# Start-up reordering: per-channel vector constants built later, first-half norm steps regrouped, gate weights loaded half by half

A Trainium2 kernel in Tile, reviewed for correctness before it was run.

## The reference

~~~python
import math
import jax, jax.numpy as jnp
from jax import lax
import numpy as np
D_MODEL = 1024
BATCH = 1
SEQ = 1024
DEPTH = 1
RWKV_WIDTH = D_MODEL // 2
RWKV_HEAD = 64
RWKV_HEADS = RWKV_WIDTH // RWKV_HEAD
DECAY_RANK = 64
AAA_RANK = 64
GATE_RANK = 128
RWKV_SPLITS = (RWKV_WIDTH, 2 * RWKV_WIDTH, 3 * RWKV_WIDTH,
               3 * RWKV_WIDTH + DECAY_RANK, 3 * RWKV_WIDTH + DECAY_RANK + AAA_RANK)
N_RWKV_COLS = 3 * RWKV_WIDTH + DECAY_RANK + AAA_RANK + GATE_RANK
LNX_EPS = 64e-5
S5_WIDTH = D_MODEL // 2
S5_GROUP = 16
S5_GROUPS = S5_WIDTH // S5_GROUP
S5_STATE = 64
STEP_MIN = 1e-3
STEP_MAX = 1e-1
N_IN_COLS = N_RWKV_COLS + S5_WIDTH + 2 * D_MODEL
D_FF = 256 * ((8 * D_MODEL // 3 + 255) // 256)
CONV_WIDTH = 3
NORM_EPS = 1e-6
kernel_name = 'hybrid_rwkv7_s5_gated_merge_convffn'
def rms_norm(x, g):
    xf = x.astype(jnp.float32)
    y = xf * lax.rsqrt(jnp.mean(xf * xf, axis=-1, keepdims=True) + NORM_EPS)
    return y.astype(x.dtype) * g
def token_shift(p, mu):
    prev = jnp.pad(p, ((0, 0), (1, 0), (0, 0)))[:, :-1]
    return p + (prev - p) * mu
def wkv7_scan(r, decay, k, v, a_vec, b_vec):
    bsz, _, nh, n = r.shape
    def step(S, inp):
        r_t, w_t, k_t, v_t, a_t, b_t = inp
        sa = jnp.einsum('bhij,bhj->bhi', S, a_t)
        S = (S * w_t[:, :, None, :] + sa[..., None] * b_t[:, :, None, :]
             + v_t[..., None] * k_t[:, :, None, :])
        return S, jnp.einsum('bhij,bhj->bhi', S, r_t)
    xs = tuple(jnp.moveaxis(t, 1, 0) for t in (r, decay, k, v, a_vec, b_vec))
    S0 = jnp.zeros((bsz, nh, n, n), jnp.float32)
    _, ys = lax.scan(step, S0, xs)
    return jnp.moveaxis(ys, 0, 1)
def rwkv7_branch(p, mu, w0, w2, a0, a2, g2, k_k, k_a, r_k, lnx_w, lnx_b):
    dtype = p.dtype
    f32 = jnp.float32
    bsz, L, _ = p.shape
    p = token_shift(p.astype(f32), mu.astype(f32))
    r, k, v, wd, ad, gd = jnp.split(p, RWKV_SPLITS, axis=-1)
    w = -jax.nn.softplus(-(w0 + jnp.tanh(wd) @ w2)) - 0.5
    decay = jnp.exp(-jnp.exp(w))
    a = jax.nn.sigmoid(a0 + ad @ a2)
    g = jax.nn.sigmoid(gd) @ g2
    hs = (bsz, L, RWKV_HEADS, RWKV_HEAD)
    kk = (k * k_k).reshape(hs)
    kk = kk / jnp.maximum(jnp.linalg.norm(kk, axis=-1, keepdims=True), 1e-12)
    k = k * (1.0 + (a - 1.0) * k_a)
    rh, kh, vh = r.reshape(hs), k.reshape(hs), v.reshape(hs)
    ah = a.reshape(hs)
    y = wkv7_scan(rh, decay.reshape(hs), kh, vh, -kk, kk * ah)
    mean = jnp.mean(y, axis=-1, keepdims=True)
    var = jnp.mean(jnp.square(y - mean), axis=-1, keepdims=True)
    y = ((y - mean) * lax.rsqrt(var + LNX_EPS)).reshape(bsz, L, RWKV_WIDTH) * lnx_w + lnx_b
    bonus = jnp.sum(rh * kh * r_k, axis=-1, keepdims=True) * vh
    y = (y + bonus.reshape(bsz, L, RWKV_WIDTH)) * g
    return y.astype(dtype)
def s5_combine(left, right):
    a_i, b_i = left
    a_j, b_j = right
    return a_j * a_i, a_j * b_i + b_j
def s5_branch(u, a_re, a_im, b_re, b_im, c_re, c_im, d, log_step, w_glu, b_glu):
    f32 = jnp.float32
    bsz, L, _ = u.shape
    lam = lax.complex(a_re.astype(f32), a_im.astype(f32))
    dt = jnp.exp(log_step.astype(f32))[:, None]
    a_bar = jnp.exp(lam * dt)
    b_bar = ((a_bar - 1.0) / lam)[..., None] * lax.complex(b_re.astype(f32), b_im.astype(f32))
    c = lax.complex(c_re.astype(f32), c_im.astype(f32))
    ug = u.astype(f32).reshape(bsz, L, S5_GROUPS, S5_GROUP)
    bu = jnp.einsum('gpc,blgc->blgp', b_bar, ug.astype(jnp.complex64))
    a_elems = jnp.broadcast_to(a_bar, (1, L, S5_GROUPS, S5_STATE))
    _, states = lax.associative_scan(s5_combine, (a_elems, bu), axis=1)
    y = jnp.real(jnp.einsum('gcp,blgp->blgc', c, states)) + d.astype(f32).reshape(S5_GROUPS, S5_GROUP) * ug
    y = jax.nn.gelu(y.reshape(bsz, L, S5_WIDTH)).astype(u.dtype)
    return y * jax.nn.sigmoid(y @ w_glu + b_glu)
def conv_ffn(h, w_up, conv_w, conv_b, w_down):
    L = h.shape[1]
    z = h @ w_up
    zp = jnp.pad(z, ((0, 0), (CONV_WIDTH - 1, 0), (0, 0)))
    z = conv_b + sum(conv_w[j] * zp[:, j:j + L] for j in range(CONV_WIDTH))
    gate, val = jnp.split(z, 2, axis=-1)
    return (jax.nn.gelu(gate) * val) @ w_down
def setup_inputs(seed: int = 0) -> dict:
    key = jax.random.key(seed)
    ks = jax.random.split(key, 40)
    f32 = jnp.float32
    Ld, W, G, P, C, F = DEPTH, RWKV_WIDTH, S5_GROUPS, S5_STATE, S5_GROUP, D_FF
    def nrm(k, shape, scale):
        return jax.random.normal(k, shape, f32) * scale
    def gain(k, shape):
        return 1.0 + 0.05 * jax.random.normal(k, shape, f32)
    n = jnp.arange(P, dtype=f32)
    return {
        'x': nrm(ks[0], (BATCH, SEQ, D_MODEL), 1.0),
        'norm_mix_pre': gain(ks[1], (Ld, D_MODEL)),
        'norm_mix_post': gain(ks[2], (Ld, D_MODEL)),
        'norm_ffn_pre': gain(ks[3], (Ld, D_MODEL)),
        'norm_ffn_post': gain(ks[4], (Ld, D_MODEL)),
        'w_in': nrm(ks[5], (Ld, D_MODEL, N_IN_COLS), D_MODEL ** -0.5),
        'b_gate': nrm(ks[6], (Ld, 2 * D_MODEL), 0.02),
        'rwkv_shift_mu': jax.random.uniform(ks[7], (Ld, N_RWKV_COLS), f32, 0.0, 1.0),
        'rwkv_w0': jax.random.uniform(ks[8], (Ld, W), f32, -6.0, -1.0),
        'rwkv_w2': nrm(ks[9], (Ld, DECAY_RANK, W), 0.1 * DECAY_RANK ** -0.5),
        'rwkv_a0': nrm(ks[10], (Ld, W), 0.1),
        'rwkv_a2': nrm(ks[11], (Ld, AAA_RANK, W), 0.1 * AAA_RANK ** -0.5),
        'rwkv_g2': nrm(ks[12], (Ld, GATE_RANK, W), GATE_RANK ** -0.5),
        'rwkv_k_k': 0.85 + 0.05 * jax.random.normal(ks[13], (Ld, W), f32),
        'rwkv_k_a': gain(ks[14], (Ld, W)),
        'rwkv_r_k': nrm(ks[15], (Ld, RWKV_HEADS, RWKV_HEAD), 0.3),
        'rwkv_lnx_w': gain(ks[16], (Ld, W)),
        'rwkv_lnx_b': nrm(ks[17], (Ld, W), 0.02),
        's5_a_re': -0.5 + 0.01 * jax.random.normal(ks[18], (Ld, G, P), f32),
        's5_a_im': math.pi * n + 0.01 * jax.random.normal(ks[19], (Ld, G, P), f32),
        's5_b_re': nrm(ks[20], (Ld, G, P, C), (2 * C) ** -0.5),
        's5_b_im': nrm(ks[21], (Ld, G, P, C), (2 * C) ** -0.5),
        's5_c_re': nrm(ks[22], (Ld, G, C, P), P ** -0.5),
        's5_c_im': nrm(ks[23], (Ld, G, C, P), P ** -0.5),
        's5_d': nrm(ks[24], (Ld, S5_WIDTH), 1.0),
        's5_log_step': jax.random.uniform(ks[25], (Ld, G), f32, math.log(STEP_MIN), math.log(STEP_MAX)),
        's5_w_glu': nrm(ks[26], (Ld, S5_WIDTH, S5_WIDTH), S5_WIDTH ** -0.5),
        's5_b_glu': nrm(ks[27], (Ld, S5_WIDTH), 0.02),
        'w_branch_rwkv': nrm(ks[28], (Ld, W, D_MODEL), W ** -0.5),
        'w_branch_s5': nrm(ks[29], (Ld, S5_WIDTH, D_MODEL), S5_WIDTH ** -0.5),
        'w_out': nrm(ks[30], (Ld, D_MODEL, D_MODEL), D_MODEL ** -0.5),
        'ffn_w_up': nrm(ks[31], (Ld, D_MODEL, 2 * F), D_MODEL ** -0.5),
        'ffn_conv_w': nrm(ks[32], (Ld, CONV_WIDTH, 2 * F), CONV_WIDTH ** -0.5),
        'ffn_conv_b': nrm(ks[33], (Ld, 2 * F), 0.02),
        'ffn_w_down': nrm(ks[34], (Ld, F, D_MODEL), F ** -0.5),
    }
def reference(x, norm_mix_pre, norm_mix_post, norm_ffn_pre, norm_ffn_post, w_in, b_gate,
              rwkv_shift_mu, rwkv_w0, rwkv_w2, rwkv_a0, rwkv_a2, rwkv_g2, rwkv_k_k, rwkv_k_a,
              rwkv_r_k, rwkv_lnx_w, rwkv_lnx_b, s5_a_re, s5_a_im, s5_b_re, s5_b_im, s5_c_re,
              s5_c_im, s5_d, s5_log_step, s5_w_glu, s5_b_glu, w_branch_rwkv, w_branch_s5, w_out,
              ffn_w_up, ffn_conv_w, ffn_conv_b, ffn_w_down):
    for l in range(DEPTH):
        h = rms_norm(x, norm_mix_pre[l])
        proj = h @ w_in[l]
        p_rwkv = proj[..., :N_RWKV_COLS]
        u_s5 = proj[..., N_RWKV_COLS:N_RWKV_COLS + S5_WIDTH]
        gates = jax.nn.sigmoid(proj[..., N_RWKV_COLS + S5_WIDTH:] + b_gate[l])
        g_rwkv, g_s5 = jnp.split(gates, 2, axis=-1)
        o_rwkv = rwkv7_branch(p_rwkv, rwkv_shift_mu[l], rwkv_w0[l], rwkv_w2[l], rwkv_a0[l],
                              rwkv_a2[l], rwkv_g2[l], rwkv_k_k[l], rwkv_k_a[l], rwkv_r_k[l],
                              rwkv_lnx_w[l], rwkv_lnx_b[l]) @ w_branch_rwkv[l]
        o_s5 = s5_branch(u_s5, s5_a_re[l], s5_a_im[l], s5_b_re[l], s5_b_im[l], s5_c_re[l],
                         s5_c_im[l], s5_d[l], s5_log_step[l], s5_w_glu[l], s5_b_glu[l]) @ w_branch_s5[l]
        mixed = (g_rwkv * o_rwkv + g_s5 * o_s5) @ w_out[l]
        x = x + rms_norm(mixed, norm_mix_post[l])
        h = rms_norm(x, norm_ffn_pre[l])
        f = conv_ffn(h, ffn_w_up[l], ffn_conv_w[l], ffn_conv_b[l], ffn_w_down[l])
        x = x + rms_norm(f, norm_ffn_post[l])
    return x
_drawn_inputs = setup_inputs
def setup_inputs(seed=0):
    import zlib
    import numpy as np
    out = dict(_drawn_inputs(seed))
    spreads = {}
    factors = {'b_gate': 8.0,
     'rwkv_w2': 8.0,
     'rwkv_lnx_b': 4.523,
     's5_a_re': 200.0,
     's5_b_glu': 8.0,
     'ffn_conv_b': 3.498,
     's5_a_im': 34.624,
     's5_b_re': 47.568,
     's5_b_im': 47.296,
     's5_c_re': 47.68,
     's5_c_im': 47.44,
     's5_log_step': 37.888}
    for name, (base, spread) in spreads.items():
        noise = np.random.default_rng([zlib.crc32(name.encode()), seed]).standard_normal(out[name].shape)
        drawn = base * np.exp(spread * noise) if base else spread * noise
        out[name] = __import__('jax').numpy.asarray(drawn.astype(out[name].dtype))
    for name, factor in factors.items():
        out[name] = (out[name] * factor).astype(out[name].dtype)
    return out
~~~

## The kernel before

This version passed the check below.

Parts that the change does not touch are left out, as marked.

~~~python
import math
from contextlib import ExitStack
import numpy as np
import concourse.bass as bass
import concourse.tile as tile
from concourse import mybir
F32 = mybir.dt.float32
F32R = mybir.dt.float32r
I32 = mybir.dt.int32
AF = mybir.ActivationFunctionType
ALU = mybir.AluOpType
AX = mybir.AxisListType
PSUM = bass.MemoryType.PSUM
DRAM = bass.MemoryType.DRAM
D = 1024
T = 1024
NK = D // 128
NH = 8
HD = 64
FT = 22
CDEC = math.exp(-0.5)
MAGIC = 1.5 * 2.0 ** 23
TWO_PI = 2.0 * math.pi
HS = (slice(0, 64), slice(64, 128))
SIN_SCALE = 6.2831845
VEC = {}
# ... lines 27 to 33 left out
NVEC = _o
CST = {}
# ... lines 36 to 40 left out
NCST = _o
# ... lines 42 to 60 left out
class Kern:
# ... lines 62 to 72 left out
    def t4(self, shape):
        return self.s5p.tile(list(shape), F32, tag="T4", name=self.nm("t4"), bufs=NT4)
    def t2(self, dt=F32, shape=(128, 512)):
        return self.work.tile(list(shape), dt, tag="T2", name=self.nm("t2"))
    def ev(self, shape=(128, 512)):
        return self.evp.tile(list(shape), F32, tag="ev", name=self.nm("ev"))
    def mmp(self):
        return self.ps.tile([128, 1024], F32, tag="mm", name=self.nm("mm"), bufs=2)
    def gmp(self):
# ... lines 82 to 84 left out
        return self.ps.tile([128, 512], F32, tag="gm", name=self.nm("gm"), bufs=self.ngm)
    def rp(self, shape=(128, 512)):
        return self.ps.tile(list(shape), F32, tag="rp", name=self.nm("rp"), bufs=2)
    def chp(self, par=None):
        tag = "ch" if par is None else f"ch{par}"
        return self.ps.tile([128, 512], F32, tag=tag, name=self.nm("ch"), bufs=2)
    def chk(self, bufs=2):
        return self.psx.tile([128, 1024], F32, tag="chk", name=self.nm("chk"), bufs=bufs)
    def chb(self):
        return self.psx.tile([128, 512], F32, tag="chb", name=self.nm("chb"), bufs=2)
    def vec(self, name, i):
        o, _ = VEC[name]
        return self.vecs[:, o + i:o + i + 1]
    def cst(self, name):
        o, n = CST[name]
        return self.csts[:, o:o + n]
    def rsqrt(self, x, n, tag):
        nc = self.nc
        V = nc.vector
        y = self.small.tile([128, n], F32, tag=tag + "y", name=self.nm("rsy"), bufs=2)
        h = self.small.tile([128, n], F32, tag=tag + "h", name=self.nm("rsh"), bufs=2)
# ... lines 106 to 113 left out
    def load_w(self, *srcs):
        nc = self.nc
        wh, wl = [], []
        with self.tc.high_priority(HPW):
            for src in srcs:
                for o in range(0, src.shape[1], 512):
                    n = min(512, src.shape[1] - o)
                    h = self.wp.tile([128, 512], F32R, tag="wh", name=self.nm("wh"), bufs=NWH)
                    l = self.wp.tile([128, 512], F32R, tag="wl", name=self.nm("wl"), bufs=NWL)
                    f = self.wp.tile([128, 512], F32, tag="wf", name=self.nm("wf"), bufs=NWF)
# ... lines 124 to 155 left out
    def drive(self, lanes):
        lanes = [[prio, gen, 0.0] for prio, gen in lanes]
        while lanes:
            for lane in lanes:
# ... lines 160 to 162 left out
                if ready() if callable(ready) else ready <= self.now:
                    with self.tc.high_priority(prio):
                        r = next(gen, None)
                    if r is None:
# ... lines 167 to 177 left out
    def background(self):
        while self.fill and not self.pause:
            with self.tc.high_priority(self.fill_prio):
                c = next(self.fill[0], None)
            if c is not None:
# ... lines 183 to 196 left out
    def hsplit(self, x, k, hp, half=False, eng=None):
        hi = hp.tile([128, 512], F32R, tag=f"hh{k}", name=self.nm("hh"), bufs=1)
        lo = hp.tile([128, 512], F32R, tag=f"hl{k}", name=self.nm("hl"), bufs=1)
# ... lines 200 to 205 left out
    def tm(self):
        return self.nrt.tile([128, 512], F32, tag="Tm", name=self.nm("tm"), bufs=NTM)
    def tx(self):
        return self.nrm.tile([128, 512], F32, tag="Tx", name=self.nm("tx"), bufs=NTX)
    def square_into(self, acc, x):
        sq = self.tm()
        self.nc.scalar.activation(sq, x, AF.Square)
        if acc is not None:
            self.nc.vector.tensor_tensor(sq, sq, acc, ALU.add)
        return sq
    def rstd(self, ss, eps, scale):
        v = self.small.tile([128, 4], F32, tag="rv", name=self.nm("rv"), bufs=2)
        self.nc.vector.tensor_scalar(v, ss[:, :4], scale, eps, ALU.mult, ALU.add)
        return self.rsqrt(v, 4, "nr")
    def spread(self, bc, y):
        for tb in range(4):
            self.nc.tensor.matmul(bc[:, tb * 128:(tb + 1) * 128], y[:, tb:tb + 1].to_broadcast([128, 128]),
                                  self.cst("ident"), start=tb == 0, stop=True, skip_group_check=True)
    def setup(self):
        nc = self.nc
        self.vecs = self.const.tile([128, NVEC], F32, name="vecs")
        self.csts = self.const.tile([128, NCST], F32, name="csts")
        nc.gpsimd.dma_start(self.csts[:, 0:128], self.a["cst"][:, 0:128])
        o, n = VEC["g_mix_pre"]
        nc.scalar.dma_start(self.vecs[:, o:o + n], self.a["vec"][:, o:o + n])
        for x, y in ((0, o), (o + n, NVEC)):
            if y > x:
                nc.gpsimd.dma_start(self.vecs[:, x:y], self.a["vec"][:, x:y])
        self.ones1 = self.const.tile([128, 1], F32, name="ones1")
        nc.gpsimd.memset(self.ones1, 1.0)
        self.last = self.const.tile([128, 14], F32, name="last")
        self.edge = self.const.tile([128, 4 * FT], F32, name="edge")
        self.hpi = self.const.tile([128, 1], F32, name="hpi")
        nc.gpsimd.memset(self.hpi, math.pi / 2)
        o, n = VEC["mu"]
        self.mu1 = self.const.tile([128, n], F32, name="mu1")
        nc.vector.tensor_scalar(self.mu1, self.vecs[:, o:o + n], -1.0, 1.0, ALU.mult, ALU.add)
        self.hb = {}
        for name in ("b_gate", "w0", "a0", "b_glu"):
            o, n = VEC[name]
            t = self.const.tile([128, n], F32, name="hb_" + name)
            nc.vector.tensor_scalar(t, self.vecs[:, o:o + n], 0.5, None, ALU.mult)
            self.hb[name] = t
        o, n = VEC["k_a"]
        self.ka_h = self.const.tile([128, n], F32, name="ka_h")
        self.ka_1 = self.const.tile([128, n], F32, name="ka_1")
        nc.vector.tensor_scalar(self.ka_h, self.vecs[:, o:o + n], 0.5, None, ALU.mult)
        nc.vector.tensor_scalar(self.ka_1, self.vecs[:, o:o + n], -0.5, 1.0, ALU.mult, ALU.add)
    def s5_setup(self):
        nc, V = self.nc, self.nc.vector
        c = self.s5c
        a = self.a
        self.s5 = s = {}
        with self.tc.tile_pool(reuse_waits="tile", name="s5tmp", bufs=1) as pool:
            def sm(n=32, dt=F32):
                return pool.tile([128, n], dt, name=self.nm("sm"))
            lr, li, ls = sm(), sm(), sm()
            nc.scalar.dma_start(ls, a["s5_ls"])
            nc.scalar.dma_start(lr, a["s5_a"][0])
            nc.scalar.dma_start(li, a["s5_a"][1])
            def behind(op):
                if self.splits:
                    self.tc.add_manual_dep(op.ins, self.splits[-1][1].ins.name, ORDER)
            def ts(x, s1, s2, o0, o1=None, out=None, n=32):
                y = out if out is not None else sm(n)
                if o1 is None:
                    behind(V.tensor_scalar(y, x, s1, None, o0))
                else:
                    behind(V.tensor_scalar(y, x, s1, s2, o0, o1))
                return y
            def tt(x, y, op, n=32):
                z = sm(n)
                behind(V.tensor_tensor(z, x, y, op))
                return z
            def stt(x, sc, y, o0, o1):
                z = sm()
                behind(V.scalar_tensor_tensor(z, x, sc, y, o0, o1))
                return z
            def rnd(x, sc):
# ... lines 285 to 318 left out
            PI_ = 3.1415925
            def sincos(x):
# ... lines 321 to 323 left out
                if self.splits:
                    self.tc.add_manual_dep(op.ins, self.last_wh.ins.name, ORDER)
                op = nc.scalar.activation(ab, x, AF.Abs)
                if self.splits:
                    self.tc.add_manual_dep(op.ins, self.last_wh.ins.name, ORDER)
# ... lines 329 to 343 left out
            s["fh"] = c.tile([128, 32], F32, name="s5fh")
            s["fl"] = c.tile([128, 32], F32, name="s5fl")
# ... lines 346 to 373 left out
            def halves(top, bot, name):
                y = c.tile([128, 32], F32, name=name)
# ... lines 376 to 384 left out
            s["rho"] = c.tile([128, 32], F32, name="s5rho")
            V.tensor_tensor(s["rho"], r4, r4, ALU.mult)
            ar = c.tile([128, 9, 32], F32, name="s5ar")
            ai = c.tile([128, 9, 32], F32, name="s5ai")
# ... lines 389 to 392 left out
            for w in (1, 2, 4):
# ... lines 394 to 396 left out
                t1 = pool.tile([128, w, 32], F32, name=self.nm("pw"))
                t2 = pool.tile([128, w, 32], F32, name=self.nm("pw"))
# ... lines 399 to 401 left out
                t1 = pool.tile([128, w, 32], F32, name=self.nm("pw"))
                t2 = pool.tile([128, w, 32], F32, name=self.nm("pw"))
# ... lines 404 to 407 left out
            q1 = c.tile([128, 9, 32], F32, name="s5q1")
            q2 = c.tile([128, 9, 32], F32, name="s5q2")
# ... lines 410 to 414 left out
            s["d"] = c.tile([16, 32], F32, name="s5d")
            nc.sync.dma_start(s["d"], a["s5_d"])
    def s5_load(self, b):
        g8 = slice(b * 8, b * 8 + 8)
        self.s5w[b] = []
        for n, j in (("s5_b", 0), ("s5_b", 1), ("s5_c", 0), ("s5_c", 1)):
            t = self.s5c.tile([128, 8, 16], F32, tag=f"{n}{j}", name=self.nm(n), bufs=2)
            self.nc.sync.dma_start(t, self.a[n][j, :, g8, :])
            self.s5w[b].append(t)
    def s5_tables(self, b, d):
# ... lines 425 to 431 left out
        def small():
            return self.s5p.tile([128, 8, 16], F32, tag="sml", bufs=6, name=self.nm("sml"))
# ... lines 434 to 448 left out
        ca = self.s5p.tile([128, 8, 9, 16], F32, tag="ca", name=self.nm("ca"), bufs=2)
        ct = self.s5p.tile([128, 8, 9, 16], F32, tag="ct", name=self.nm("ct"))
        cb = self.s5p.tile([128, 8, 9, 16], F32, tag="cb", name=self.nm("cb"), bufs=2)
# ... lines 452 to 457 left out
        ct2 = self.s5p.tile([128, 8, 9, 16], F32, tag="ct", name=self.nm("ct"))
# ... lines 459 to 462 left out
        wT = self.s5p.tile([128, 8, 3, 64], F32, tag="wT", name=self.nm("wT"))
# ... lines 464 to 469 left out
        kpad = self.s5p.tile([16, 8, 15, 16], F32, tag="kpad", name=self.nm("kpad"))
# ... lines 471 to 475 left out
        dg = self.s5p.tile([16, 8, 16], F32, tag="dg", name=self.nm("dg"))
# ... lines 477 to 534 left out
    def rwkv_setup(self):
        nc = self.nc
        self.S = [self.rk.tile([128, 2, 64], F32, name=f"S{g}") for g in range(2)]
        for g in range(2):
            nc.gpsimd.memset(self.S[g], 0.0)
    def tg(self, tag, bufs, shape=(128, 512), dt=F32, pool=None):
        return (pool or self.rk).tile(list(shape), dt, tag=tag, name=self.nm(tag), bufs=bufs)
    def rwkv_tiles(self, d, g, th):
# ... lines 543 to 549 left out
        d["md"] = self.dram.tile([2, 2, 16, 32, 32], F32, tag="md", name=self.nm("md"), bufs=3)
        d["bv"] = self.dram.tile([2, 128, 512], F32, tag="bv", name=self.nm("bv"), bufs=3)
    def rwkv_front(self, d, u):
# ... lines 553 to 574 left out
        sv = self.small.tile([128, 8], F32, tag="sv", name=self.nm("sv"), bufs=2)
# ... lines 576 to 578 left out
        if self.levelled is not None:
            self.tc.add_manual_dep(scan.ins, self.levelled.ins.name, ORDER)
# ... lines 581 to 584 left out
        tk = self.tg("ld", NLD)
        A.activation(tk, ta, AF.Identity, bias=self.ka_1[:, p:p + 1], scale=self.ka_h[:, p:p + 1])
        V.tensor_tensor(tk, tk, k, ALU.mult)
        for h, sl in enumerate(HS):
# ... lines 589 to 652 left out
    def rwkv_inv(self, d):
# ... lines 654 to 667 left out
        xds = self.dram.tile([32, 2, 8, 4, 32], F32, tag="xd", name=self.nm("xd"), bufs=2)
# ... lines 669 to 677 left out
    def rwkv_level(self, d):
        A, V = self.nc.scalar, self.nc.vector
# ... lines 680 to 703 left out
    def rwkv_chain(self, d):
# ... lines 705 to 716 left out
        def keep(pg):
            t = self.small.tile([128, 2, 64], F32, tag="p1", name=self.nm("p1"), bufs=2)
# ... lines 719 to 725 left out
        for c in range(8):
# ... lines 727 to 738 left out
            spt = self.small.tile([128, 2, 64], F32, tag="spt", name=self.nm("spt"), bufs=1)
# ... lines 740 to 759 left out
    def urgent(self, gen):
        while True:
            with self.tc.high_priority(HPN - HP2):
                r = next(gen, None)
            if r is None:
                return
            yield r
    def rwkv_out(self, d):
# ... lines 768 to 782 left out
        mean = self.small.tile([128, 16], F32, tag="lm", name=self.nm("lm"), bufs=2)
# ... lines 784 to 786 left out
        var = self.small.tile([128, 16], F32, tag="lv", name=self.nm("lv"), bufs=2)
# ... lines 788 to 813 left out
    def inproj(self, *jobs, between=None):
        ws = [self.load_w(self.a["w_in"][mt]) for mt, _ in jobs]
        for th in (1, 0) if between else (0, 1):
            for w, (_, use) in zip(ws, jobs):
                ps = self.gmp()
                yield from self.mm3_steps(ps, w, 0, [h[0] for h in self.h[th]], [h[1] for h in self.h[th]])
                use(th, ps)
            if between and th:
                between()
    def load_x(self, th, pool, xs, n):
        for k in range(len(xs), n):
            x = pool.tile([128, 512], F32, name=self.nm("x"), tag="x", bufs=16)
            self.nc.sync.dma_start(x, self.a["x"][k * 128:k * 128 + 128, th * 512:th * 512 + 512])
            xs.append(x)
    def norm(self, th, xs, pool):
        nc, tc = self.nc, self.tc
        if th == 0:
            self.raw += [self.pair(1, k) for k in range(NK)]
        yield
        ss = self.chk()[:, 0:512]
        for k in range(0, NK, 2):
            sq = [pool.tile([128, 512], F32, tag="sq", name=self.nm("sq"), bufs=8) for _ in range(2)]
            for i in range(2):
                x, g = xs[k + i], self.vec("g_mix_pre", k + i)
                if th == 0:
                    hi, lo = self.raw[k + i]
                    nc.scalar.activation(hi, x, AF.Identity, scale=g)
                    nc.vector.scalar_tensor_tensor(lo, x, g, hi.bitcast(F32), ALU.mult, ALU.subtract)
                op = nc.scalar.activation(sq[i], x, AF.Square)
                if th and k == i == 0:
                    tc.add_manual_dep(op.ins, self.splits[4][0].ins.name, ORDER)
            op = nc.vector.tensor_tensor(sq[0], sq[0], sq[1], ALU.add)
            if th and k == 0:
                tc.add_manual_dep(op.ins, self.splits[4][1].ins.name, ORDER)
            self.sumsq(ss, sq[0], k == 0)
            yield
        y = self.rstd(ss, 1e-6, 1.0 / D)
        yield
        bc = self.chk()[:, 0:512]
        self.spread(bc, y)
        if th == 0:
            self.rbc = pool.tile([128, 512], F32, tag="rbc", name=self.nm("rbc"))
            nc.scalar.copy(self.rbc, bc)
            yield
        h = []
        for k in range(NK):
            nc.vector.scalar_tensor_tensor(xs[k], xs[k], self.vec("g_mix_pre", k), bc, ALU.mult, ALU.mult)
            h.append(self.hsplit(xs[k], k, self.hp[th]))
            self.splits.append(self.split_ops)
        self.h[th] = h
    def shifted(self, ps, mt, th):
        V = self.nc.vector
        y = self.ev()
        mu = self.vec("mu", mt)
        self.nc.scalar.activation(y, ps, AF.Identity, scale=self.mu1[:, mt:mt + 1])
        V.scalar_tensor_tensor(y[:, 1:512], ps[:, 0:511], mu, y[:, 1:512], ALU.mult, ALU.add)
        if th == 0:
            V.tensor_copy(self.last[:, mt:mt + 1], ps[:, 511:512])
        else:
            V.scalar_tensor_tensor(y[:, 0:1], self.last[:, mt:mt + 1], mu, y[:, 0:1], ALU.mult, ALU.add)
        return y
    def shifted_into(self, xs, mt):
        nc = self.nc
        def use(th, ps):
            y = self.shifted(ps, mt, th)
            if mt == 12:
# ... lines 880 to 886 left out
    def lowrank(self, xs, js):
        nc = self.nc
        for j, hb, dst in js:
            w = self.load_w(self.a["w_lr"][j])
            for th in range(2):
                for p in range(4):
# ... lines 893 to 902 left out
    def rkv(self, p):
        for mt in (4 + p, p, 8 + p):
            def use(th, ps):
                y = self.shifted(ps, mt, th)
                self.nc.gpsimd.dma_start(self.RKV[mt][:, th * 512:th * 512 + 512], y)
            yield from self.inproj((mt, use))
    def mix_in(self):
        def mixed(a, b, n):
            for i, c in enumerate(a):
                yield c
                if i % n == n - 1:
                    c = next(b, None)
                    if c is not None:
                        yield c
            yield from b
        self.load_u8(self.stored)
        xs = [[], []]
        yield from self.inproj((12, self.shifted_into(xs[0], 12)))
        yield from mixed(self.rkv(0), self.lowrank(xs[0], ((0, "w0", self.TZ), (1, "a0", self.TA))), 3)
        yield from self.inproj((13, self.shifted_into(xs[1], 13)))
        yield from mixed(self.rkv(1), self.lowrank(xs[1], ((2, None, self.TG),)), 4)
        self.mixed_in = True
        for p in (2, 3):
            yield from self.rkv(p)
    def gate_tiles(self, *ms, abreast=False):
        def use(m, th, ps):
            t = self.ev()
            self.nc.scalar.activation(t, ps, AF.Tanh, bias=self.hb["b_gate"][:, m:m + 1], scale=0.5)
            self.nc.gpsimd.dma_start(self.GT[m][:, th * 512:th * 512 + 512], t)
        if abreast:
            ws = [self.load_w(self.a["w_in"][18 + m]) for m in ms]
            for th in range(2):
                ps = [self.gmp() for _ in ms]
                xs = [[x[i] for x in self.h[th]] for i in range(2)]
                for _ in zip(*(self.mm3_steps(p, w, 0, *xs) for p, w in zip(ps, ws))):
                    yield 1.36
                for m, p in zip(ms, ps):
                    use(m, th, p)
            return
        yield from self.inproj(*((18 + m, lambda th, ps, m=m: use(m, th, ps)) for m in ms),
                               between=self.merge_values if 15 in ms else None)
    def load_u8(self, b):
        self.nc.sync.dma_start(self.u8[b], self.US[b].rearrange("i c g n -> (i c) g n"))
        self.s5_in_done = b
    def s5_in(self, bs, th, ws, raw=False):
        h = self.raw if raw else self.h[th]
        xh, xl = [x[0] for x in h], [x[1] for x in h]
        ps = [self.gmp() for _ in bs]
        for _ in zip(*(self.mm3_steps(p, w, 0, xh, xl) for p, w in zip(ps, ws))):
            yield 1.36
        for b, p in zip(bs, ps):
            y = self.ev((128, 8, 64))
            t, p = [x.rearrange("p (n j) -> p n j", j=8) for x in (self.rbc, p)]
            if raw:
                self.nc.vector.tensor_tensor(y.rearrange("p i n -> p n i"), p[:, :, ::-1], t[:, :, ::-1], ALU.mult)
            else:
                self.nc.scalar.copy(y.rearrange("p i n -> p n i"), p[:, :, ::-1])
            self.nc.sync.dma_start(self.US[b].rearrange("i c g n -> (c g) i n")[:, :, th * 64:th * 64 + 64], y)
    def s5_ws(self, bs):
        r = [[self.load_w(self.a["w_in"][14 + b][:, o:o + 512]) for b in bs] for o in (0, 512)]
        return [[x + y for x, y in zip(p, q)] for p, q in zip(*r)]
    def start(self, xp):
        tc = self.tc
        def go(gen, n=1):
            for _ in range(n):
                with tc.high_priority(HPN if gen in norms else HPW):
                    next(gen, None)
        with tc.high_priority(HPN):
            self.setup()
            ws, xs = [[None] * 2, [None] * 2], [[], []]
            def half_w(o):
                for i in range(2):
                    with tc.high_priority(HPN - HPW):
                        w = self.load_w(self.a["w_in"][16 + i][:, o:o + 512])
                    ws[0][i] = [a + b for a, b in zip(ws[0][i], w)] if o else w
            half_w(0)
            self.load_x(0, xp, xs[0], 6)
            half_w(512)
            self.load_x(0, xp, xs[0], 8)
            norms = [self.norm(0, xs[0], xp)]
        go(norms[0])
        consts = self.s5_setup()
        with tc.high_priority(HPS):
            next(consts)
        a = self.s5_in((2, 3), 0, ws[0], True)
        for k in range(4):
            go(norms[0])
            go(a, 2)
        with tc.high_priority(HPF - HPW):
            ws[1] = self.s5_ws((0, 1))
        go(norms[0])
        b = self.s5_in((0, 1), 0, ws[1], True)
        with tc.high_priority(HPW):
            self.load_x(1, xp, xs[1], 8)
            norms.append(self.norm(1, xs[1], xp))
        go(norms[1])
        with tc.high_priority(HP):
            self.nc.sync.dma_start(self.csts[:, 128:NCST], self.a["cst"][:, 128:NCST])
            self.s5w = {}
            self.s5_load(0)
            self.s5_load(1)
        go(b, 3)
        go(norms[0])
        with tc.high_priority(HPN - HPW):
            go(a)
        go(norms[0])
        for _ in range(5):
            go(norms[1])
            go(b)
        with tc.high_priority(HPN - HPW):
            go(b)
        g = self.gate_tiles(0, 1, abreast=True)
        go(g, 5)
        go(norms[1], 2)
        go(g, 4)
        self.ws01 = self.s5_ws((0, 1))
        with tc.high_priority(HPS):
            next(consts, None)
        self.started = g
# ... lines 1022 to 1030 left out
    def pair(self, where, k):
        hp = self.hp[where]
        return tuple(hp.tile([128, 512], F32R, tag=f"{n}{k}", name=self.nm(n), bufs=1) for n in ("hh", "hl"))
    def lx(self):
        return self.lxp.tile([128, 512], F32R, tag="lx", name=self.nm("lx"))
    def s5_y(self, t, b, th):
        self.nc.gpsimd.dma_start(t, self.YU[b][th].rearrange("c g j n -> (c g) j n"))
        y = self.nc.scalar.activation(t, t, AF.Gelu_apprx_tanh)
        if self.squared is not None:
            self.tc.add_manual_dep(y.ins, self.squared.ins.name, ORDER)
# ... lines 1041 to 1045 left out
    def glu_tile(self, m, xs, t, y, to, ahead=False):
        nc = self.nc
        w = self.load_w(self.a["w_glu"][m])
        if ahead:
            y = lambda v=y(): v
# ... lines 1051 to 1056 left out
    def gate(self, j, m, th, br, t, out):
        nc = self.nc
        w = self.load_w(self.a["w_br"][j, m])
        (nc.gpsimd if th else nc.sync).dma_start(t, self.GT[8 * j + m][:, th * 512:th * 512 + 512])
        ps = self.gmp()
# ... lines 1062 to 1072 left out
    def merge_values(self):
        if not self.xs0:
            for b in range(4):
                y = self.hp[1].tile([128, 8, 64], F32, tag=f"hh{b}", name=self.nm("y"), bufs=1)
# ... lines 1077 to 1086 left out
    def merge(self, mg):
# ... lines 1088 to 1093 left out
        for i in range(NK + MGAP):
            if i < NK:
                first.append(self.hp[0].tile([128, 512], F32, tag=f"h{'lh'[i // 4]}{i % 4}", name=self.nm("hl"), bufs=1))
# ... lines 1097 to 1104 left out
    def et(self, shape=(128, 512)):
        return self.early.tile(list(shape), F32, tag="et", name=self.nm("et"), bufs=NET)
    def slots(self, n, k):
        return [self.early.tile([128, 512], F32R, tag=f"{n}{2 * k + i}", name=self.nm("e"), bufs=1) for i in range(2)]
# ... lines 1109 to 1128 left out
    def merge_s5(self, first):
# ... lines 1130 to 1132 left out
        for m in range(NK):
# ... lines 1134 to 1138 left out
            first.append(self.early.tile([128, 512], F32, tag=f"ex{m}", name=self.nm("e"), bufs=1))
# ... lines 1140 to 1181 left out
    def outproj_tile(self, th, m, mg, mx):
        w = self.load_w(self.a["w_out"][m])
        ps = self.gmp()
        yield from self.mm3_steps(ps, w, 0, [x[0] for x in mg], [x[1] for x in mg])
        self.outproj_end(th, m, mx, ps)
    def outproj_end(self, th, m, mx, ps):
        nc, hp = self.nc, self.hp[th]
        y = hp.tile([128, 512], F32, tag=f"hl{m}", name=self.nm("mx"), bufs=1)
        nc.scalar.copy(y, ps)
        mx.append(y)
        sq = hp.tile([128, 512], F32, tag=f"hh{m}", name=self.nm("sq"), bufs=1)
# ... lines 1193 to 1196 left out
    def outproj(self, th, mg, mx):
        yield from self.skewed([(self.load_w(self.a["w_out"][m]), lambda ps, m=m: self.outproj_end(th, m, mx, ps))
                                for m in range(2)], mg, range(NK), 2)
        for m in range(2, NK):
            yield from self.outproj_tile(th, m, mg, mx)
    def mid_norms(self, th, mx):
# ... lines 1203 to 1223 left out
        for k in KORD:
            if th:
                y = self.y1[k] = self.y1p.tile([128, 512], F32, tag=f"y1{k}", name=self.nm("y1"), bufs=1)
# ... lines 1227 to 1233 left out
    def prep_t(self):
        V, q = self.nc.vector, self.nc.sync
        def keep(n, j, x):
            hi, lo = [self.topp.tile([128, 512], F32R, tag=f"{c}{n}{j}", name=self.nm("t"), bufs=1) for c in "hl"]
# ... lines 1238 to 1254 left out
    def ahead(self):
        for i in range(NFIRST + 2, FT):
            w = self.load_w(self.a["w_up"][i][:, 512:1024])
            ps = self.gmp()
            yield from self.mm3_steps(ps, w, 0, [h[0] for h in self.h[0][4:8]], [h[1] for h in self.h[0][4:8]])
# ... lines 1260 to 1275 left out
    def up1_steps(self, i, th):
        w = self.load_w(self.a["w_up"][i])
        ps = self.gmp()
        yield from self.mm3_steps(ps, w, 0, [h[0] for h in self.h[th]], [h[1] for h in self.h[th]])
        return self.conv1(ps, i, th)
    def up1_pair(self, i, th):
        y = []
        yield from self.skewed([(self.load_w(self.a["w_up"][j]), lambda ps, j=j: y.append(self.conv1(ps, j, th)))
                                for j in (i, FT + i)], self.h[th], KORD, 2)
        return y
# ... lines 1286 to 1297 left out
    def upt(self, tag, dt=F32, bufs=1):
        return self.up[tag].tile([128, 1024], dt, tag=tag, name=self.nm(tag), bufs=bufs)
    def fast_weights(self, i, a1):
        nc, V, hp = self.nc, self.nc.vector, self.hp[1]
        L, R = slice(0, 512), slice(512, 1024)
# ... lines 1303 to 1318 left out
        s4 = [hp.tile([128, 512], F32R, tag=f"h{c}3", name=self.nm("w"), bufs=1) for c in "hl"]
# ... lines 1320 to 1329 left out
    def fast_up(self, begun):
# ... lines 1331 to 1333 left out
        def keep(n, i, ps):
            t = self.hp[1].tile([128, 512], F32, tag=f"h{'hl'[i % 2]}{n}", name=self.nm("p"), bufs=1)
# ... lines 1336 to 1394 left out
    def down(self, dq0, dqf, dqt, dqa, dqs, dqb):
        nc, V, A = self.nc, self.nc.vector, self.nc.scalar
        mm = nc.tensor.matmul
        HF = FT // 2
        groups = DGROUPS
        ng = len(groups)
        def wide(pool, tag, dt=F32, bufs=1):
            return pool.tile([128, 1024], dt, tag=tag, name=self.nm(tag), bufs=bufs)
        def cache(tag, g):
            n = len(groups[g])
            pool = {"A": dq0 if g < 4 else dqt, "T": dqt, "S": dqa, "B": dqa if g < 3 else dqb}[tag]
            return pool.tile([128, 512 * n], F32, tag=f"{tag}{g}", name=self.nm(tag), bufs=1)
# ... lines 1407 to 1471 left out
        def bank(m):
            return self.ps.tile([128, 512], F32, tag=f"d{m}", name=self.nm("d"), bufs=1)
# ... lines 1474 to 1485 left out
        def ft(tag):
            return dqf.tile([128, 512], F32, tag=tag, name=self.nm(tag), bufs=1)
        def squares(th, x):
            sq = dqa.tile([128, 512], F32, tag="sq", name=self.nm("sq"), bufs=4)
# ... lines 1490 to 1537 left out
        def middle(g):
# ... lines 1539 to 1543 left out
            elif g == 1:
                bc = bank(1)
                self.spread(bc, d["y"])
                d["bc"] = dq0.tile([128, 512], F32, tag="bc", name=self.nm("bc"), bufs=1)
# ... lines 1548 to 1566 left out
    def build(self):
        tc, nc = self.tc, self.nc
        with tc.tile_pool(reuse_waits="tile", name="const", bufs=1) as self.const, tc.tile_pool(reuse_waits="tile", name="small", bufs=1) as self.small, \
                tc.tile_pool(name="dram", bufs=1, space=DRAM) as self.dram:
            def dr(n, shape=(128, T)):
                return self.dram.tile(list(shape), F32, name=n)
# ... lines 1573 to 1585 left out
            with tc.manual_schedule(engines={mybir.EngineType.PE}), \
                    tc.tile_pool(reuse_waits="tile", name="pad", bufs=1, side="right") as pad:
                self.nc.gpsimd.memset(pad.tile([128, 40], F32, name="pad"), 0.0)
                with tc.tile_pool(reuse_waits="tile", name="hp0", bufs=1, side="right") as hp0, \
                        tc.tile_pool(reuse_waits="tile", name="hp1", bufs=1, side="right") as hp1, ExitStack() as tops:
                    self.hp = (hp0, hp1)
                    with ExitStack() as low:
                        self.wp = low.enter_context(tc.tile_pool(reuse_waits="tile", name="wp", bufs=1))
                        self.front_half()
                        self.tail = True
                        self.ps = tops.enter_context(tc.tile_pool(reuse_waits="tile", name="psd", **psum))
                        self.y1p = low.enter_context(tc.tile_pool(reuse_waits="tile", name="y1p", bufs=1))
                        self.nrt = low.enter_context(tc.tile_pool(reuse_waits="tile", name="nrt", bufs=1))
                        self.nrm = low.enter_context(tc.tile_pool(reuse_waits="tile", name="nrm", bufs=1))
                        mx = []
                        with tc.tile_pool(reuse_waits="tile", name="work2", bufs=NT2B) as self.work:
                            self.mix_out(mx)
                        self.early_stack.close()
                        self.topp = tops.enter_context(tc.tile_pool(reuse_waits="tile", name="topp", bufs=1, side="right"))
                        self.work = low.enter_context(tc.tile_pool(reuse_waits="tile", name="work3", bufs=NT2C))
# ... lines 1606 to 1612 left out
                        for i in (NFIRST, NFIRST + 1):
                            wh, wl = self.load_w(self.a["w_up"][i])
                            begun[i] = self.begin(i, {n + 1: ((wh[n], wl[n]), 0) for n in range(2)})
                    with tc.tile_pool(reuse_waits="tile", name="upz", bufs=1) as upz, tc.tile_pool(reuse_waits="tile", name="ups", bufs=1) as ups, \
                            tc.tile_pool(reuse_waits="tile", name="upr", bufs=1) as upr, tc.tile_pool(reuse_waits="tile", name="upy", bufs=1) as upy:
# ... lines 1618 to 1620 left out
                with ExitStack() as st:
                    def pool(n, **k):
                        return st.enter_context(tc.tile_pool(reuse_waits="tile", name=n, bufs=1, **k))
# ... lines 1624 to 1627 left out
    def mix_out(self, mx):
        mg = []
        merge = self.merge_rk(self.first, mg)
        with self.tc.high_priority(HPW):
            next(merge)
        self.fill += [merge, self.outproj(1, mg, mx)]
        self.drive([(HP2, self.mid_norms(0, self.mx0))])
        self.drain()
    def front_half(self):
# ... lines 1637 to 1645 left out
        with tc.tile_pool(reuse_waits="tile", name="lxp", bufs=4) as self.lxp, tc.tile_pool(reuse_waits="tile", name="s5c", bufs=1) as self.s5c, \
                tc.tile_pool(reuse_waits="tile", name="u8p", bufs=1) as u8p, tc.tile_pool(reuse_waits="tile", name="eva", bufs=NEVA) as self.evp, \
                tc.tile_pool(reuse_waits="tile", name="psx", bufs=1, space=PSUM) as self.psx:
            self.ps, self.ngm = self.psx, 4
            self.u8 = [u8p.tile([128, 8, 128], F32, name=f"u8_{b}") for b in range(4)]
            with tc.tile_pool(reuse_waits="tile", name="xp", bufs=1) as xp:
# ... lines 1652 to 1654 left out
            with tc.tile_pool(reuse_waits="tile", name="s5p", bufs=1) as self.s5p:
# ... lines 1656 to 1660 left out
        self.rka = self.early_stack.enter_context(tc.tile_pool(reuse_waits="tile", name="rka", bufs=1, side="right"))
        with tc.tile_pool(reuse_waits="tile", name="rk", bufs=1) as self.rk, tc.tile_pool(reuse_waits="tile", name="evb", bufs=NEV) as self.evp, \
                tc.tile_pool(reuse_waits="tile", name="psy", bufs=1, space=PSUM) as self.psx:
# ... lines 1664 to 1685 left out
    def prep_lane(self, u):
        for i, d in enumerate(self.ds):
# ... lines 1688 to 1692 left out
            if u:
                yield 0, lambda: self.fronts == 2 * i + 2
                with self.tc.high_priority(HPW):
                    self.rwkv_inv(d)
                self.inverse, self.prep = self.now + T_INV, i
# ... lines 1698 to 1704 left out
    def chain_lane(self, mg):
        out = None
        for i, d in enumerate(self.ds):
# ... lines 1708 to 1716 left out
            if i == 3:
                self.early_stack.close()
                self.early = self.early_stack.enter_context(self.tc.tile_pool(reuse_waits="tile", name="early", bufs=1, side="right"))
# ... lines 1720 to 1735 left out
T_LD, T_LT = 14.0, 3.0
NEVA = 4
T_KN, T_BK, T_GR, T_INV, T_LV, T_CH, T_LN, T_LF = 17.0, 13.0, 2.5, 62.0, 1.0, 0.8, 16.0, 14.5
T_X, T_GLU = 3.0, 25.0
T_N0, T_RS, T_N1, T_N2, T_N4, T_N5, T_N3 = 2.5, 4.0, 2.2, 5.0, 1.6, 24.0, 2.0
NET = 5
T_PN = 8.0
KORD = (0, 4, 1, 5, 2, 6, 3, 7)
MGAP = 3
PACE, CREDIT = 0.8, 2.0
NLD = 10
NWH = 4
NWL = 4
NWF = 2
NEV = 3
NFIRST = 1
DGROUPS = ((0, 1), (2, 3), (10,), (4, 5), (6, 7), (8, 9))
OUTORD = ((0, 1, 2, 3, 4, 5, 6, 7), (4, 5, 6, 7, 0, 1, 2, 3))
NT2C = 7
NSET = 3
NSB = 2
NT4 = 8
NG = 12
ADDV = (1, 3, 5, 7)
ACCV = (1, 3, 5, 6, 7)
MIDP = 150
HPW, HPS, HPF, HPN = 400000, 450000, 470000, 500000
ORDER = mybir.DependencyInfo(mybir.DependencyClass.NoSync, mybir.DependencyReason.SCHED_ONLY)
HP, HP2 = 100000, 200000
NT2B = 15
NTX = 6
NTM = 4
_INS = ("x", "w_in", "vec", "cst", "w_lr", "w_glu", "w_br", "w_out", "w_up", "w_down",
        "s5_a", "s5_ls", "s5_b", "s5_c", "s5_d")
def _layout(i):
    i = {k: np.asarray(v) for k, v in i.items()}
    f = {k: v[0] for k, v in i.items()}
    p = np.arange(512).reshape(4, 8, 16).transpose(0, 2, 1).reshape(-1)
    q = np.arange(f["w_in"].shape[1])
    q[14 * 128:18 * 128] = 14 * 128 + p
    f["w_in"] = f["w_in"][:, q]
    f["s5_w_glu"], f["s5_b_glu"] = f["s5_w_glu"][p][:, p], f["s5_b_glu"][p]
    f["w_branch_s5"] = f["w_branch_s5"][p]
# ... lines 1779 to 1791 left out
    return {
        "x": np.ascontiguousarray(f["x"].T), "w_in": tiles(f["w_in"]), "vec": np.ascontiguousarray(vec),
        "cst": _constants(), "w_lr": lr, "w_glu": tiles(f["s5_w_glu"]),
        "w_br": np.stack([tiles(f["w_branch_rwkv"]), tiles(f["w_branch_s5"])]), "w_out": tiles(f["w_out"]),
# ... lines 1796 to 1802 left out
def kernel(**inputs):
# ... lines 1804 to 1808 left out
    for name in _INS:
        a = np.ascontiguousarray(lay[name])
        arrays[f"in_{name}_dram"] = a
        args[name] = nc.dram_tensor(f"in_{name}_dram", a.shape, mybir.dt.from_np(a.dtype), kind="ExternalInput").ap()
    out = nc.dram_tensor("out_0_dram", (D, T), F32, kind="ExternalOutput").ap()
    with tile.TileContext(nc) as tc:
        Kern(tc, args, out).build()
    r = _run(nc, [arrays], core_ids=[0])
    return np.ascontiguousarray(np.asarray(r.results[0]["out_0_dram"]).T).reshape(1, T, D)
~~~

## The change

The change shortens the start of the kernel. The small Vector ops that derive `mu1`, `hb`, `ka_h` and `ka_1` move out of `setup` into `setup_vecs`, which is traced later and ordered behind the last add of squares of the first norm, so they no longer stand in front of the critical path while their DMA arrives. In the first norm each sum-of-squares matmul is emitted one step later, so TensorE runs the projection matmuls that are ready before it waits on the squares. The paired gate tiles load both tiles' first weight halves before the second halves, as the S5 weights already do, which is the order their matmuls use them.

~~~diff
--- before.py
+++ after.py
@@ -236,22 +236,26 @@
         self.last = self.const.tile([128, 14], F32, name="last")
         self.edge = self.const.tile([128, 4 * FT], F32, name="edge")
         self.hpi = self.const.tile([128, 1], F32, name="hpi")
         nc.gpsimd.memset(self.hpi, math.pi / 2)
+    def setup_vecs(self):
+        def behind(op):
+            self.tc.add_manual_dep(op.ins, self.summed.ins.name, ORDER)
+        nc = self.nc
         o, n = VEC["mu"]
         self.mu1 = self.const.tile([128, n], F32, name="mu1")
-        nc.vector.tensor_scalar(self.mu1, self.vecs[:, o:o + n], -1.0, 1.0, ALU.mult, ALU.add)
+        behind(nc.vector.tensor_scalar(self.mu1, self.vecs[:, o:o + n], -1.0, 1.0, ALU.mult, ALU.add))
         self.hb = {}
         for name in ("b_gate", "w0", "a0", "b_glu"):
             o, n = VEC[name]
             t = self.const.tile([128, n], F32, name="hb_" + name)
-            nc.vector.tensor_scalar(t, self.vecs[:, o:o + n], 0.5, None, ALU.mult)
+            behind(nc.vector.tensor_scalar(t, self.vecs[:, o:o + n], 0.5, None, ALU.mult))
             self.hb[name] = t
         o, n = VEC["k_a"]
         self.ka_h = self.const.tile([128, n], F32, name="ka_h")
         self.ka_1 = self.const.tile([128, n], F32, name="ka_1")
-        nc.vector.tensor_scalar(self.ka_h, self.vecs[:, o:o + n], 0.5, None, ALU.mult)
-        nc.vector.tensor_scalar(self.ka_1, self.vecs[:, o:o + n], -0.5, 1.0, ALU.mult, ALU.add)
+        behind(nc.vector.tensor_scalar(self.ka_h, self.vecs[:, o:o + n], 0.5, None, ALU.mult))
+        behind(nc.vector.tensor_scalar(self.ka_1, self.vecs[:, o:o + n], -0.5, 1.0, ALU.mult, ALU.add))
     def s5_setup(self):
         nc, V = self.nc, self.nc.vector
         c = self.s5c
         a = self.a
@@ -842,12 +846,17 @@
                 op = nc.scalar.activation(sq[i], x, AF.Square)
                 if th and k == i == 0:
                     tc.add_manual_dep(op.ins, self.splits[4][0].ins.name, ORDER)
             op = nc.vector.tensor_tensor(sq[0], sq[0], sq[1], ALU.add)
+            if th == 0:
+                self.summed = op
             if th and k == 0:
                 tc.add_manual_dep(op.ins, self.splits[4][1].ins.name, ORDER)
+            if th == 0:
+                yield
             self.sumsq(ss, sq[0], k == 0)
-            yield
+            if th:
+                yield
         y = self.rstd(ss, 1e-6, 1.0 / D)
         yield
         bc = self.chk()[:, 0:512]
         self.spread(bc, y)
@@ -929,9 +938,9 @@
             t = self.ev()
             self.nc.scalar.activation(t, ps, AF.Tanh, bias=self.hb["b_gate"][:, m:m + 1], scale=0.5)
             self.nc.gpsimd.dma_start(self.GT[m][:, th * 512:th * 512 + 512], t)
         if abreast:
-            ws = [self.load_w(self.a["w_in"][18 + m]) for m in ms]
+            ws = self.half_ws([18 + m for m in ms])
             for th in range(2):
                 ps = [self.gmp() for _ in ms]
                 xs = [[x[i] for x in self.h[th]] for i in range(2)]
                 for _ in zip(*(self.mm3_steps(p, w, 0, *xs) for p, w in zip(ps, ws))):
@@ -958,9 +967,11 @@
             else:
                 self.nc.scalar.copy(y.rearrange("p i n -> p n i"), p[:, :, ::-1])
             self.nc.sync.dma_start(self.US[b].rearrange("i c g n -> (c g) i n")[:, :, th * 64:th * 64 + 64], y)
     def s5_ws(self, bs):
-        r = [[self.load_w(self.a["w_in"][14 + b][:, o:o + 512]) for b in bs] for o in (0, 512)]
+        return self.half_ws([14 + b for b in bs])
+    def half_ws(self, ms):
+        r = [[self.load_w(self.a["w_in"][m][:, o:o + 512]) for m in ms] for o in (0, 512)]
         return [[x + y for x, y in zip(p, q)] for p, q in zip(*r)]
     def start(self, xp):
         tc = self.tc
         def go(gen, n=1):
@@ -987,8 +998,10 @@
         a = self.s5_in((2, 3), 0, ws[0], True)
         for k in range(4):
             go(norms[0])
             go(a, 2)
+        with tc.high_priority(HPS):
+            self.setup_vecs()
         with tc.high_priority(HPF - HPW):
             ws[1] = self.s5_ws((0, 1))
         go(norms[0])
         b = self.s5_in((0, 1), 0, ws[1], True)
~~~

## The check

The check is the build for the chip, then a run in the instruction-level simulator with its race detector on. The run must end, and the outputs must be finite and agree with the reference within bounds. The ways it can end:

A. it passes
B. a data race: two accesses to the same memory (SBUF, PSUM or DRAM) that nothing orders, a PSUM bank conflict among them
C. a semaphore race: a wait that different increments can meet, or an increment or clear that is not ordered with a wait and can change what the wait sees
D. deadlock or hang: instructions wait on each other for ever, whether the build finds the cycle, the simulator stops, or the run times out
E. NaN or inf turns up in an output or on the way
F. wrong values: finite, but they differ from the reference by more than the check allows
G. a read of memory that was never written or still holds another tile's data, or an access out of bounds
H. the build refuses the kernel: no space, an operand or instruction that the hardware rules do not allow, or a check of the builder such as low-precision accumulation
I. the chip stops the program with an error

## The review, before the run

**Generator step count.** This is the most exposed part, because `start` drives `norms[0]` by hand.
- Before, `norm(0)` took one opening step, four steps of squares plus `sumsq`, one `rstd` step, one `spread`/`rbc` step and one final step: eight.
- After, the `yield` stands before `sumsq`. Steps 2 to 5 emit the squares of k=0,2,4,6, and steps 3 to 5 first emit the previous `sumsq`. Step 6 emits `sumsq` for k=6 and then `rstd`. The total is still eight.
- `start` calls `go(norms[0])` 1+4+1+1+1 = 8 times. `self.rbc` is made in step 7, before the `go(a)` that reads it. `self.h[0]` and `self.splits` are filled in step 8, before `b` ends and before `norms[1]` reads `self.splits[4]`.
- For `th == 1` the `if th: yield` keeps the old place.

**TensorE order.** PE is scheduled manually, so traced order is issue order. It becomes a(k0,k1), sumsq0, a(k2,k3), sumsq2, a(k4,k5), sumsq4, a(k6,k7), sumsq6. The matmuls of `a` read `hi`/`lo` of `self.raw`, written in the same norm step, and the `ws[0]` halves loaded before. None waits on a `sumsq`, so there is no cycle.

**PSUM.** `ss` is one `chk` tile and `a` writes `gm` tiles. 2×2 banks of `chk` plus 4 of `gm` make 8. The Trainium skill's PSUM page says a first matmul clears bits only in its own bank, so interleaving with `a` cannot disturb the sum in `ss`. The `first` argument is still `k == 0`. `chk` tiles are first written in the order ss0, bc0, ss1, as before.

**`sq` lifetime.** The tag has `bufs=8` and the first norm makes 4×2 = 8 tiles. Holding `sq[0]` one step longer reuses nothing early. `norms[1]` starts its squares after step 8, past sumsq6.

**`setup_vecs`.**
- `self.summed` is set in steps 2 to 5. The call comes after that loop, so it names the k=6 add. The edge points backward in the trace and stays on Vector, in the form that `s5_setup` already uses. It only orders; the RAW on `vecs` is still tracked from its DMA.
- Consumers are `shifted` (`mu1`), `gate_tiles` (`hb["b_gate"]`), and the low-rank, GLU and RWKV code. All shown ones are traced later; the first is `g = self.gate_tiles(0, 1, abreast=True)`. The norm and `s5_in` use neither `mu1` nor `hb`. The left-out lines of `s5_setup` run earlier, but nothing shown there touches them.
- Creating `const` tiles after `xp` is open is not new in kind: `s5c` and `small` already gain new tags under later pools. Sizes, names and `bufs=1` are unchanged, so total space is the same.

**Gate weights.**
- `half_ws` is the old `s5_ws` body with the tile index passed in. `s5_ws` passes `14 + b` as before; the gate passes `18 + m`.
- Concatenating `x + y` gives `[h0, h1]` per tile for `wh` and for `wl`, the layout of one full `load_w`. `s5_in` already hands that list form to `mm3_steps`.
- Slots: two tiles × two halves = 4 against `NWH = NWL = 4`. All four are held over both `th` values either way. `b` takes 3+5+1 = 9 steps and is fully traced before `g`, so its weights are freed by earlier PE work. The order h0,h0,h1,h1 matches the order in which `b` frees its slots.
- `self.ws01` needs the gate weights freed by the rest of `g`, the same condition as before. The later `last_wh` order edges still point at the `ws01` loads.

**Numerics.** The products and the order of accumulation within each sum are the same; only the interleaving between banks moves.

**Least trust.** The new order edge in `setup_vecs`, together with slot scheduling around the gate and `ws01` loads, because part of `load_w` and `s5_setup` is not shown. Every data dependence and order edge traced there runs forward; the `ws01` slots wait for the rest of `g`, which is traced later.

Chances: A 92%, B 1%, C 1%, D 2.5%, E 0.5%, F 1%, G 0.5%, H 1%, I 0.5%.

Forecast: A.

## The result

The version passed the check. It also gave the right result on a Trainium2 chip.

## An earlier try

An earlier version of this change read memory that it had not written, or went out of bounds:

~~~text
RuntimeError: Attempt to read data for sbuf tensor hh_21_257 (id: 37) accessed memory that's uninitialized
~~~

From that version to this one:

~~~diff
--- before.py
+++ after.py
@@ -845,20 +845,23 @@
                     nc.vector.scalar_tensor_tensor(lo, x, g, hi.bitcast(F32), ALU.mult, ALU.subtract)
                 op = nc.scalar.activation(sq[i], x, AF.Square)
                 if th and k == i == 0:
                     tc.add_manual_dep(op.ins, self.splits[4][0].ins.name, ORDER)
             op = nc.vector.tensor_tensor(sq[0], sq[0], sq[1], ALU.add)
             if th == 0:
                 self.summed = op
             if th and k == 0:
                 tc.add_manual_dep(op.ins, self.splits[4][1].ins.name, ORDER)
+            if th == 0:
+                yield
             self.sumsq(ss, sq[0], k == 0)
-            yield
+            if th:
+                yield
         y = self.rstd(ss, 1e-6, 1.0 / D)
         yield
         bc = self.chk()[:, 0:512]
         self.spread(bc, y)
         if th == 0:
             self.rbc = pool.tile([128, 512], F32, tag="rbc", name=self.nm("rbc"))
             nc.scalar.copy(self.rbc, bc)
             yield
         h = []
@@ -987,23 +990,21 @@
             self.load_x(0, xp, xs[0], 6)
             half_w(512)
             self.load_x(0, xp, xs[0], 8)
             norms = [self.norm(0, xs[0], xp)]
         go(norms[0])
         consts = self.s5_setup()
         with tc.high_priority(HPS):
             next(consts)
         a = self.s5_in((2, 3), 0, ws[0], True)
-        go(a, 2)
-        for k in range(3):
+        for k in range(4):
+            go(norms[0])
             go(a, 2)
-            go(norms[0])
-        go(norms[0])
         with tc.high_priority(HPS):
             self.setup_vecs()
         with tc.high_priority(HPF - HPW):
             ws[1] = self.s5_ws((0, 1))
         go(norms[0])
         b = self.s5_in((0, 1), 0, ws[1], True)
         with tc.high_priority(HPW):
             self.load_x(1, xp, xs[1], 8)
             norms.append(self.norm(1, xs[1], xp))
~~~

## Which parts matter

Each of these was run through the same check:

- the change without its part at lines 247 to 247 (from `nc.vector.tensor_scalar(t, self.vecs[:, o:o + n], 0.5, None, ALU.mult)`) of the kernel before: passed the check
- the change without its part at lines 252 to 253 (from `nc.vector.tensor_scalar(self.ka_h, self.vecs[:, o:o + n], 0.5, None, A`) of the kernel before: passed the check

## Why

The riskiest place is the interleaving of two generators in `start`, and the earlier try settles it. `a = self.s5_in((2, 3), 0, ws[0], True)` emits TensorE matmuls that read the `hi`/`lo` pairs in `self.raw`. Those pairs are written only inside the norm's loop, by `nc.scalar.activation(hi, x, AF.Identity, scale=g)` and the `scalar_tensor_tensor` into `lo`.

The opening step of `norms[0]` creates the pairs and writes nothing. In this version each trip runs `go(norms[0])` and then `go(a, 2)`, so trip 0 traces the writes of pairs 0 and 1 before matmuls that can read them, and so on to pairs 6 and 7. The lines of `mm3_steps` are left out. One pair per step is inferred from eight steps of `a` in the loop and one more `go(a)` that evacuates.

The earlier try had `go(a, 2)` in front of the loop and `go(a, 2)` before `go(norms[0])` inside it. The matmuls were therefore traced ahead of the writes of the pairs they read. TensorE is scheduled manually in traced order, and a read traced first has no earlier write to wait for. The simulator reported "Attempt to read data for sbuf tensor hh_21_257 (id: 37) accessed memory that's uninitialized". The name `hh` fits the pairs; which pair it was is not printed.

This version puts projection matmuls ahead of the sum-of-squares matmul by moving the `yield` instead. Squares and add are emitted, then the step ends, `a` emits two steps, and the next norm step begins with `self.sumsq(ss, sq[0], k == 0)` for the previous pair. The variables `sq` and `k` still hold the previous trip's values there, because the generator resumes inside that trip.

The step count of the first norm stays at eight: one opening, four in the loop, one ending after `rstd`, one after `rbc`, one final. `start` calls it 1+4+1+1+1 times. Had both yields been left active for `th == 0`, there would be twelve steps, and the last `go(a)` would read `self.rbc` before it exists (not run).

`setup_vecs` is traced after the loop, so `self.summed` names the add of k=6, and before `gate_tiles` first reads `self.hb["b_gate"]`. Called before the loop it would find no `self.summed`; called after the nine gate steps it would come too late for `self.hb` (neither run). The order edges themselves do not carry correctness where they were tested. The runs without the edited `hb` line, and without the edited `ka_h`/`ka_1` lines, both passed. The edge on `mu1` was not run alone.

For the gate weights, `half_ws` joins the halves with `x + y`, the form `s5_ws` already gave to `mm3_steps`. Two tiles times two halves take four `wh` and four `wl` slots against `NWH = 4` and `NWL = 4`, the number taken before. The run with everything passed, so the new load order causes no deadlock. No run isolates it.

The evidence does not show the flags inside `sumsq`. By the Trainium skill's PSUM page, a first matmul clears status bits only in the bank it writes, so matmuls into `gm` tiles placed between two `sumsq` calls do not reset `ss`.

## On a chip

The result states that this version also gave the right result on a Trainium2 chip, so correct values there are not open for that run. Whether the start became shorter, which is what the reordering is for, is shown neither by the simulator pass nor by anything else printed.

## The review in hindsight

The forecast was right. The step that decided it was the TensorE trace: "The matmuls of `a` read `hi`/`lo` of `self.raw`, written in the same norm step". That is the condition the earlier try violated, and the review checked it along with the count of eight steps.

Its ranking was mixed. It called the hand-driven step count "the most exposed part", but put least trust in "The new order edge in `setup_vecs`, together with slot scheduling around the gate and `ws01` loads". The two tested groups of those order edges could each be dropped without harm, while the failure on record, in the earlier try, came from the order of `go(a, 2)` and `go(norms[0])`, which the review checked in its TensorE trace.

One statement is loose: "The left-out lines of `s5_setup` run earlier". `consts` is advanced twice in the lines shown, and the second `next(consts, None)` comes after `setup_vecs`, so part of that generator runs later. This does no harm to the argument: the later part comes after the constants are built, and the earlier part used nothing from them in the version that passed.

## What to carry to other kernels

When generators that emit instructions are interleaved by hand, write out for each call which tiles it writes and which it reads, and check that every read is traced after its write; here, running one generator's calls ahead of the other's was enough for a read of unwritten memory. To delay one instruction, moving the `yield` around it can be safer than advancing its neighbour, but check that the number of steps still matches the calls and that each read still follows its write. Keep scheduling-only edges apart from dependences that carry data: here two groups of such edges could be taken out, one group at a time, and the check still passed.
